# A change to a kernel

A Trainium2 kernel in Tile. Each change is traced through the code before it is run; then its result is given, and at the end why.

## The inputs

From the reference program:

~~~python
D_MODEL = 1024
BATCH = 1
SEQ = 512
DEPTH = 2
D_MIX = D_MODEL
W_GROUP = D_MIX // 4
HEAD_DIM = 64
ROT_DIM = HEAD_DIM // 4
ROPE_THETA = 500000.0
Q_BLOCK = 128
EPS = 1e-6
DSA_HEADS = W_GROUP // HEAD_DIM
IDX_HEADS = 8
IDX_DIM = 32
IDX_ROT = IDX_DIM // 4
DSA_TOPK = 256
NSA_HEADS = W_GROUP // HEAD_DIM
CMP_LEN = 32
CMP_STRIDE = 16
SLC_BLOCK = 64
SLC_TOPN = 16
WINDOW = 512
CONV_WIDTH = 3
POOL_GROUPS = 4
POOL_WINDOWS = (2, 4, 8, 16)
POOL_CH = W_GROUP // POOL_GROUPS
D_IN = sum(w for _, w in IN_SPLITS)
kernel_name = "hybrid_parallel_dsa_nsa_conv_pool"
take_rows = jax.vmap(lambda a, i: a[i])
_drawn_inputs = setup_inputs
def setup_inputs(seed: int = 0) -> dict:
    key = jax.random.key(seed)
    ks = jax.random.split(key, 11)
    f32 = jnp.float32
    x = jax.random.normal(ks[0], (BATCH, SEQ, D_MODEL), f32)
    norm_w = 1.0 + 0.1 * jax.random.normal(ks[1], (DEPTH, D_MODEL), f32)
    w_in = jax.random.normal(ks[2], (DEPTH, D_MODEL, D_IN), f32) * D_MODEL ** -0.5
    w_out = jax.random.normal(ks[3], (DEPTH, D_MIX, D_MODEL), f32) * D_MIX ** -0.5
    conv_w = jax.random.normal(ks[4], (DEPTH, CONV_WIDTH, W_GROUP), f32) * CONV_WIDTH ** -0.5
    pe_cmp = 0.02 * jax.random.normal(ks[5], (DEPTH, CMP_LEN, HEAD_DIM), f32)
    w_cmp_k = jax.random.normal(ks[6], (DEPTH, CMP_LEN * HEAD_DIM, HEAD_DIM), f32) * (CMP_LEN * HEAD_DIM) ** -0.5
    w_cmp_v = jax.random.normal(ks[7], (DEPTH, CMP_LEN * HEAD_DIM, HEAD_DIM), f32) * (CMP_LEN * HEAD_DIM) ** -0.5
    pool_w = jax.random.normal(ks[8], (DEPTH, POOL_GROUPS, POOL_CH, POOL_CH), f32) * POOL_CH ** -0.5
    pool_scale = 1.0 + 0.1 * jax.random.normal(ks[9], (DEPTH, W_GROUP), f32)
    final_norm_w = 1.0 + 0.1 * jax.random.normal(ks[10], (D_MODEL,), f32)
    return {"x": x, "norm_w": norm_w, "w_in": w_in, "w_out": w_out, "conv_w": conv_w,
            "pe_cmp": pe_cmp, "w_cmp_k": w_cmp_k, "w_cmp_v": w_cmp_v, "pool_w": pool_w,
            "pool_scale": pool_scale, "final_norm_w": final_norm_w}
def setup_inputs(seed=0):
    import zlib
    import numpy as np
    out = dict(_drawn_inputs(seed))
    spreads = {}
    factors = {'pe_cmp': 8.0}
    for name, (base, spread) in spreads.items():
        noise = np.random.default_rng([zlib.crc32(name.encode()), seed]).standard_normal(out[name].shape)
        drawn = base * np.exp(spread * noise) if base else spread * noise
        out[name] = __import__('jax').numpy.asarray(drawn.astype(out[name].dtype))
    for name, factor in factors.items():
        out[name] = (out[name] * factor).astype(out[name].dtype)
    return out
~~~

## The kernel

This version passes the check below. Parts that the changes do not touch are left out, as marked.

~~~python
import inspect
import re
from contextlib import ExitStack
import numpy as np
import concourse.bass as bass
import concourse.tile as tile
from concourse import mybir
from concourse._compat import with_exitstack
F32 = mybir.dt.float32
F32R = mybir.dt.float32r
BF16 = mybir.dt.bfloat16
AF = mybir.ActivationFunctionType
OP = mybir.AluOpType
AX = mybir.AxisListType
PSUM = bass.MemoryType.PSUM
P = 128
T = 512
NT = T // P
DM = 1024
KC = DM // P
DEPTH = 2
HD = 64
NH = 4
IH = 8
ID = 32
TOPK = 128
BIG = 10
# ... lines 28 to 35 stand in the diff
    def cs(pos, half):
        inv = (500000.0 ** (-np.arange(half) / half)).astype(np.float32)
        ang = (pos.astype(np.float32)[:, None] * inv[None, :]).astype(np.float64)
        c, s = np.cos(ang).astype(np.float32), np.sin(ang).astype(np.float32)
        return np.concatenate([c, c, -s, s], axis=1)
    for i in range(NT):
        pos = i * P + np.arange(P)
        tb[:, TB64 + 32 * i : TB64 + 32 * i + 32] = cs(pos, 8)
        tb[:, TB32 + 16 * i : TB32 + 16 * i + 16] = cs(pos, 4)
    tb[:32, TBC : TBC + 32] = cs(16 * np.arange(32) + 31, 8)
    for j in range(2):
        for h in range(2):
            w = (2, 4, 8, 16)[2 * j + h]
            rows = slice(64 * h, 64 * h + 64)
            tb[rows, TBN + 16 * j : TBN + 16 * j + 16] = 1.0 / np.minimum(np.arange(16) + 1, w)
            tb[rows, TBW + j] = 1.0 / w
    return tb
class View:
# ... lines 54 to 62 left out
    def bitcast(self, dt):
        return self._then(self.idx, "bitcast", (dt,), {})
    def to_broadcast(self, shape):
        return self._then(np.broadcast_to(self.idx, shape), "to_broadcast", (shape,), {})
    def rearrange(self, pattern, **sizes):
        def sides(s):
            return [t.strip("()").split() for t in re.findall(r"\([^)]*\)|\S+", s)]
        left, right = (sides(s) for s in pattern.split("->"))
        dims = {}
        for names, size in zip(left, self.shape):
            known = [sizes.get(n) for n in names]
            rest = size // int(np.prod([k for k in known if k]))
            dims.update((n, k if k else rest if len(names) > 1 else size) for n, k in zip(names, known))
        flat = [n for names in left for n in names]
        a = self.idx.reshape([dims[n] for n in flat])
        a = a.transpose([flat.index(n) for names in right for n in names])
        a = a.reshape([int(np.prod([dims[n] for n in names])) for names in right])
        return self._then(a, "rearrange", (pattern,), sizes)
    def region(self):
        n = self.tile.n
        rows = self.idx.reshape(self.idx.shape[0], -1)
        hit = np.zeros(n, bool)
        hit[rows[0] % n] = True
        return int(rows[0, 0]) // n, int(rows[-1, 0]) // n + 1, int.from_bytes(np.packbits(hit).tobytes(), "big")
# ... lines 87 to 93 left out
class Tile:
# ... lines 95 to 104 left out
    def real(self):
        if self.made is None:
# ... lines 107 to 109 left out
class Place:
    def __init__(self, pool, tag, bufs):
        self.pool, self.tag, self.bufs = pool, tag, bufs
# ... lines 113 to 115 left out
    def safe(self, t):
        for k, y in enumerate(self.waiting):
            if y is t:
                return True
            live = sum(1 for h in self.holds if h is not None and h.last >= y.first)
# ... lines 121 to 123 left out
    def tile(self, shape, dtype, name):
        t = Tile(self, shape, dtype, name)
        return t.view
# ... lines 127 to 139 left out
        self.tape, self.eng, self.real = tape, eng, real
# ... lines 141 to 144 left out
START = {"PE": 0, "DVE": 0, "ACT": 800, "POOL": 750, "SP": 800}
# ... lines 146 to 175 left out
class Tape:
# ... lines 177 to 183 left out
                        (("PE", nc.tensor), ("DVE", nc.vector), ("ACT", nc.scalar), ("POOL", nc.gpsimd),
                         ("SP", nc.sync))}
    def tile(self, pool, shape, dtype, name, tag, bufs=1):
        if tag not in self.places:
            self.places[tag] = Place(pool, tag, bufs)
        return self.places[tag].tile(shape, dtype, name)
    def staged(self, fn):
# ... lines 191 to 206 left out
    def record(self, eng, name, args, kw):
# ... lines 208 to 217 left out
        op.before = {}
# ... lines 219 to 228 left out
        for views, writes in ((op.ins, False), (op.outs, True)):
            for v in views:
                r0, r1, bits = v.region()
# ... lines 232 to 261 left out
    def cost(self, op):
# ... lines 263 to 269 left out
        if op.name == "dma_start":
            run = 4 * int(out.shape[-1] if out is not None else n)
            rows = n * (out.shape[0] if out is not None else P) * 4 // run
# ... lines 273 to 336 left out
    def schedule(self):
# ... lines 338 to 342 left out
        order = []
# ... lines 344 to 379 left out
        while len(order) < len(ops):
# ... lines 381 to 408 left out
            order.append(op)
            stale.add(e)
            for t in op.tiles:
                pl = t.place
                if t.slot is None:
# ... lines 414 to 425 left out
            for o in op.behind:
                o.left -= 1
                o.ready = max(o.ready, s + (occ if e == "PE" else op.dur + OWN[e]) if o.eng == e else s + op.seen + o.late)
# ... lines 429 to 432 left out
        return order
# ... lines 434 to 440 left out
    def play(self):
        order = self.schedule()
        for op in order:
            if op.group:
                op.kw["start"] = op.kw["stop"] = False
        for run, flag in ((order, "start"), (order[::-1], "stop")):
# ... lines 447 to 451 left out
        for op in order:
# ... lines 453 to 457 left out
def trunk(ctx: ExitStack, tc: tile.TileContext, x, norm_w, w_in, w_out, conv_w, pe_cmp, w_cmp_k, w_cmp_v,
          pool_w, pool_scale, final_norm_w, table, out):
    tape = Tape(tc.nc)
    x = x[0]
    out = out[0]
    V, S, G, PE, SP = (tape.engines[e] for e in ("DVE", "ACT", "POOL", "PE", "SP"))
    class Pool:
        def __init__(self, name, bufs, space=bass.MemoryType.SB):
            self.name, self.bufs = name, bufs
            self.real = ctx.enter_context(tc.tile_pool(name=name, bufs=1, space=space))
        def tile(self, shape, dtype, name, tag=None, bufs=None):
            return tape.tile(self, shape, dtype, name, tag or name, bufs or self.bufs)
# ... lines 470 to 472 left out
    wk = Pool("wk", 2)
    sm = Pool("sm", 4)
# ... lines 475 to 477 left out
    def nm(s):
        uid[0] += 1
        return f"{s}_{uid[0]}"
    def bank(tag, bufs):
        return pp.tile([P, 512], F32, name=nm(tag), tag=tag, bufs=bufs)
    def f(ap):
        return ap.bitcast(F32)
    def lo(eng, dst, src, hi):
        eng.tensor_sub(dst, src, f(hi))
    def load_w(src, segs, early=None, start=False):
        n = sum(c for _, c in segs)
        stage = res.tile([P, KC, 384], F32, name=nm("ws"), tag=early) if early else None
        @tape.staged
        def part(h):
            if early:
                st = stage[:, 2 * h : 2 * h + 2, :]
            else:
                st = wp.tile([P, 2, 384], F32, name=nm("st"), tag="st", bufs=4)
            o = 0
            for c0, c in segs:
                SP.dma_start(
                    st[:, :, o : o + c],
                    src[h * 256 : (h + 1) * 256, c0 : c0 + c].rearrange("(k p) c -> p k c", p=P))
                o += c
            if start:
                first_loads(h)
            wh = wp.tile([P, 2, 384], F32R, name=nm("wh"), tag="wh", bufs=6)
            wl = wp.tile([P, 2, 384], F32R, name=nm("wl"), tag="wl", bufs=6)
            S.activation(wh[:, :, :n], st[:, :, :n], AF.Copy)
            for k in range(2):
                lo(V if start and k else G, wl[:, k, :n], st[:, k, :n], wh[:, k, :n])
            return [(wh[:, k, :], wl[:, k, :]) for k in range(2)]
        return Weights(part, 2)
    def load_half(src, b, homes):
        @tape.staged
        def part(k):
            st = wp.tile([P, T], F32, name=nm("st"), tag="st", bufs=4)
            SP.dma_start(st, src[k * P : (k + 1) * P, half(b)])
            hi, lw = homes(k)
            S.activation(hi, st, AF.Copy)
            lo(G, lw, st, hi)
            return [(hi, lw)]
# ... lines 520 to 526 stand in the diff
            rh, rl = (v[:, c0 : c0 + n] for v in w[k])
            st, sp = k == order[0], k == order[-1]
# ... lines 529 to 534 stand in the diff
        for k in range(KC):
            lh, ll = (v[:, c0 : c0 + P] for v in w[k])
            PE.matmul(ps, lh, act[0][:, k, :], start=k == 0, stop=False)
            PE.matmul(ps, lh, act[1][:, k, :], start=False, stop=False)
            PE.matmul(ps, ll, act[0][:, k, :], start=False, stop=k == KC - 1)
        return ps
    def half(b):
        return slice(b * T, (b + 1) * T)
    def x_tile():
        return [wk.tile([P, T], F32, name=nm("x"), tag="big", bufs=BIG) for _ in range(2)]
    @tape.staged
    def load_x(xt, src, i):
        for b in range(2):
            SP.dma_start(xt[b], src[i * P : (i + 1) * P, half(b)])
    @tape.staged
    def load_g(eng, row):
        g = [wk.tile([P, T], F32, name=nm("g"), tag="rl", bufs=2) for _ in range(2)]
        for b in range(2):
# ... lines 553 to 559 stand in the diff
    V.memset(ident, 0.0)
    G.affine_select(ident, ident, pattern=[[-1, P]], compare_op=OP.not_equal, fill=1.0, base=0, channel_multiplier=1)
    @tape.staged
    def warm():
        idle = bank("tr", 3)
        for _ in range(WARM):
            PE.transpose(idle[:, :P], ident, ident)
    warm()
    @tape.staged
    def spread():
        pg = bank("tr", 3)
        PE.transpose(pg[:, 0:KC], g_row, ident[0:KC, 0:KC])
        g_col = res.tile([P, KC], F32, name="g_col", tag="sgb")
        V.tensor_copy(g_col, pg[:, 0:KC])
        g = [bank("s", 2) for _ in range(2)]
        for k in range(KC):
            PE.transpose(g[k // 4][:, k % 4 * P : (k % 4 + 1) * P], g_col[:, k : k + 1].to_broadcast([P, P]), ident)
        return g
    g_first = spread()
    tab = const.tile([P, TBL], F32, name="tab")
    mask = const.tile([P, T], F32, name="mask")
    hide = const.tile([P, P], F32, name="hide")
    cbias = const.tile([P, NT, 32], F32, name="cbias")
# ... lines 583 to 588 left out
        return t[:, :, 0], t
    mhalf = const.tile([P, 1], F32, name="mhalf")
    G.memset(mhalf, -0.5)
    far = const.tile([P, 1], F32, name="far")
    G.memset(far, -NEG)
    cw = const.tile([P, DEPTH, 3, 2], F32, name="cw")
    psc = const.tile([P, DEPTH, 2], F32, name="psc")
    gcol = const.tile([P, DEPTH - 1, KC], F32, name="gcol")
    pw = [const.tile([P, DEPTH, 2, P], F32R, name=f"pw{s}") for s in range(2)]
    e_spread = [const.tile([P, NH, P], F32R, name=f"es{s}") for s in range(2)]
# ... lines 599 to 605 stand in the diff
            G.memset(mask, 0.0)
            G.affine_select(mask[:, 384:], mask[:, 384:], pattern=[[-1, P]], compare_op=OP.is_ge, fill=NEG, base=0,
                            channel_multiplier=1)
    @tape.staged
    def late_constants():
        G.memset(cbias, 0.0)
        G.memset(cval, 1.0)
        G.memset(hide, 0.0)
        G.affine_select(hide, hide, pattern=[[-1, P]], compare_op=OP.is_ge, fill=-NEG, base=0, channel_multiplier=1)
        G.affine_select(cbias, cbias, pattern=[[P, NT], [-16, 32]], compare_op=OP.is_ge, fill=NEG, base=-31,
                        channel_multiplier=1)
        G.affine_select(cval, cval, pattern=[[-16, 32]], compare_op=OP.is_ge, fill=0.0, base=-31, channel_multiplier=1)
        for t_ in guarded:
            G.memset(t_[:, :, 1:2], 1.0e-30)
        for t_ in e_spread:
            for o_ in range(2):
                G.memset(f(t_)[HD * o_ : HD * o_ + HD, 1 - o_ :: 2, :], 0.0)
    @tape.staged
    def channel_constants():
        st = wp.tile([P, DEPTH, 2, P], F32, name=nm("st"), tag="st", bufs=4)
        G.memset(st, 0.0)
        for l in range(DEPTH):
            for j in range(2):
                SP.dma_start(cw[:, l, :, j], conv_w[l, :, j * P : (j + 1) * P].rearrange("t p -> p t"))
                for h in range(2):
                    SP.dma_start(st[64 * h : 64 * h + 64, l, j, 64 * h : 64 * h + 64], pool_w[l, 2 * j + h])
# ... lines 632 to 634 left out
        S.activation(pw[0], st, AF.Copy)
        lo(G, pw[1], st, pw[0])
    def mean_sq(xp, acc, last=True):
        junk = wk.tile([P, T], BF16, name=nm("junk"), tag="acc", bufs=3)
        ss = sm.tile([P, 1], F32, name=nm("ss"), tag="ss", bufs=10)
        if last and acc is not None:
            V.tensor_tensor_reduce(out=junk[:, : xp.shape[-1]], in0=xp, in1=xp, scale=1.0 / DM, scalar=acc, op0=OP.mult,
                                   op1=OP.add, accum_out=ss)
            return ss
        S.activation(junk[:, : xp.shape[-1]], xp, AF.Square, scale=DM**-0.5, accum_out=ss)
# ... lines 645 to 651 stand in the diff
            V.tensor_tensor_reduce(out=junk[b], in0=xt[b], in1=xt[b], scale=1.0 / DM, scalar=part[0] if b else EPS,
                                   op0=OP.mult, op1=OP.add, accum_out=part[b])
        ms = part[1]
        G.tensor_tensor(ms, ms, mhalf, OP.pow)
        y = norm_out()
        @tape.staged
        def quarter(q):
            b, c = q // 2, slice(q % 2 * 256, q % 2 * 256 + 256)
            V.scalar_tensor_tensor(y[b][:, c], xt[b][:, c], ms, g[b][:, c], op0=OP.mult, op1=OP.mult)
            ps = bank("tr", 3)
            for j in range(2):
# ... lines 663 to 669 stand in the diff
            quarter(q)
    def norm_out():
        return [wk.tile([P, T], F32, name=nm("xn"), tag=t, bufs=NT) for t in ("qa", "qb")]
    def rms(xt, g, ms=None):
        if ms is None:
            for b in range(2):
                ms = mean_sq(xt[b], ms, False)
        G.tensor_tensor(ms, ms, mhalf, OP.pow)
        y = norm_out()
        for b in range(2):
            if g is None:
                S.activation(y[b], xt[b], AF.Copy, scale=ms)
            else:
                V.scalar_tensor_tensor(y[b], xt[b], ms, g[b], op0=OP.mult, op1=OP.mult)
        return y
    @tape.staged
    def norm_tile(i, xt, g, hT, ms=None, col=None):
        xn = rms(xt, g, ms)
        ts = slice(i * P, (i + 1) * P)
        for b in range(2):
            ps = bank("tr", 3)
            for c in range(4):
                PE.transpose(ps[:, c * P : (c + 1) * P], xn[b][:, c * P : (c + 1) * P], ident)
            p3 = ps.rearrange("p (c t) -> p c t", c=4)
            if col is not None:
                V.tensor_mul(p3, p3, col[:, 4 * b : 4 * b + 4, None].to_broadcast([P, 4, P]))
            S.activation(hT[0][:, 4 * b : 4 * b + 4, ts], p3, AF.Copy)
# ... lines 697 to 703 stand in the diff
        eng.tensor_mul(t1, z[:, :, 0:r], bc(0, r))
        eng.tensor_mul(t2[:, :, 0:half], z[:, :, half:r], bc(r, half))
        eng.tensor_mul(t2[:, :, half:r], z[:, :, 0:half], bc(r + half, half))
        eng.tensor_add(z[:, :, 0:r], t1, t2)
    def pipeline(tasks, depth=4):
        active = []
        more = True
        while more or active:
            if more and len(active) < depth:
                t = next(tasks, None)
                if t is None:
                    more = False
                else:
                    active.append(t)
            active = [t for t in active if next(t, t) is not t]
# ... lines 719 to 725 stand in the diff
        win = w_in[l]
        def tk(i):
# ... lines 728 to 746 stand in the diff
                q = qiT[j // 2][:, j % 2, :, :]
                r = slice(ID * j, ID * j + ID)
# ... lines 749 to 755 stand in the diff
            for h in range(IH):
                ps = bank("s", 2)
                PE.matmul(ps[:, :n], qiT[h % 4 // 2][0:96, h % 2, h // 4, :], kiT[:, :n], start=True, stop=True)
                S.activation(ps[:, :n], ps[:, :n], AF.Relu)
                V.scalar_tensor_tensor(a[:, :n], ps[:, :n], wi[i][:, h : h + 1],
                                       a[:, :n] if h else mask[:, T - n :], op0=OP.mult, op1=OP.add)
                if h == 3:
                    yield
        @tape.staged
        def topk(i):
            n = P * (i + 1)
            a = acc[i][:, :n]
            m8 = sm.tile([P, 8], F32, name=nm("m8"), tag="m8", bufs=2)
# ... lines 769 to 771 left out
            S.activation(a, a, AF.Relu, scale=1.0e-8, bias=far)
        qT = {}
        kTA = [res.tile([P, T], F32R, name=nm("kTA"), tag=f"kTA{s}") for s in range(2)]
        vA = res.tile([P, NT, P], F32R, name=nm("vA"), tag="vA")
        kTB = [res.tile([P, 2, 32 + T], F32R, name=nm("kTB"), tag=f"kTB{s}") for s in range(2)]
        vB = res.tile([P, NT, 2, P], F32R, name=nm("vB"), tag="vB")
        gate = {}
        def stack_q(m, i, pq):
            q = wk.tile([P, NH, P], F32R, name=nm("q" + m), tag="q" + m, bufs=NT)
            p3 = pq[:, 0 : 2 * P].rearrange("p (a t) -> p a t", a=2)
            for e in range(2):
                r, o = slice(HD * e, HD * e + HD), slice(HD - HD * e, P - HD * e)
                S.activation(q[r, e::2, :], p3[r], AF.Copy)
# ... lines 785 to 817 stand in the diff
            ps = bank("mm", 2)
            lin_tok(ps, hT, i, w, 0, 268)
            yield
            kv = ps[:, 0:256].rearrange("p (b s d) -> p b s d", b=2, s=2)
            z = wk.tile([P, P], F32, name=nm("z"), tag="ph", bufs=3)
            S.activation(z.rearrange("p (b d) -> p b d", b=2), kv[:, :, 0, :], AF.Copy)
            S.activation(vB[:, i, :, 0:HD], kv[:, :, 1, :], AF.Copy)
            lo(V, vB[:, i, :, HD:P], kv[:, :, 1, :], vB[:, i, :, 0:HD])
            gt = sm.tile([P, NH, 3], F32, name=nm("gt"), tag="gt", bufs=NT)
            S.activation(gt.rearrange("p h b -> p (h b)"), ps[:, 256:268], AF.Tanh, scale=0.5)
            G.tensor_scalar(gt, gt, 1.0, 0.5, op0=OP.add, op1=OP.mult)
            gate[i] = gt
            rope(G, z.rearrange("p (h d) -> p h d", d=HD), 2, 8, tab[:, TB64 + 32 * i : TB64 + 32 * i + 32])
            yield
            pk = bank("tr", 3)
            PE.transpose(pk[:, 0:P], z, ident)
            kh, kl = (kTB[s][:, :, 32 + i * P : 32 + (i + 1) * P] for s in range(2))
            for b in range(2):
                r, o = slice(HD * b, HD * b + HD), slice(HD - HD * b, P - HD * b)
                for rows in (r, o):
                    S.activation(kh[rows, b, :], pk[r, 0:P], AF.Copy)
                for rows in (r, o):
                    lo(V, kl[rows, b, :], pk[r, 0:P], kh[r, b, :])
# ... lines 841 to 853 stand in the diff
            for a in range(2):
                PE.transpose(pq[:, a * P : (a + 1) * P], z[:, a * P : (a + 1) * P], ident)
            stack_q("b", i, pq)
        kcT = [kTB[s][:, 1, 0:32] for s in range(2)]
        for s in range(2):
            G.memset(f(kTB[s][:, 0, 0:32]), 0.0)
        vc = res.tile([P, P], F32R, name=nm("vc"), tag="vc")
        @tape.staged
        def compress(w):
            ps = lin_ch(hT, w, 0)
            pe = sm.tile([P, 16], F32, name=nm("pe"), tag="pe", bufs=1)
            for s in range(2):
                SP.dma_start(pe[HD * s : HD * s + HD], pe_cmp[l, 16 * s : 16 * s + 16, :].rearrange("t d -> d t"))
            us = []
            for s in range(2):
                u = wk.tile([P, T], F32, name=nm("u"), tag="cd", bufs=4)
                r = ps[HD * s : HD * s + HD, :]
                S.activation(u[0:HD, :], r, AF.Copy)
                S.activation(u[HD:P, 0:496], r[:, 16:512], AF.Copy)
                G.memset(u[HD:P, 496:512], 0.0)
                u3 = u.rearrange("p (n t) -> p n t", t=16)
                G.tensor_add(u3, u3, pe[:, None, :].to_broadcast([P, 32, 16]))
                us.append(u)
            return us
        @tape.staged
        def compressed(us):
            wts = []
            for q in range(2):
                for wsrc in (w_cmp_k, w_cmp_v):
                    wt = wp.tile([P, 8, HD], F32, name=nm("st"), tag="st", bufs=4)
                    for b in range(2):
                        r0 = b * 1024 + q * 512
                        SP.dma_start(wt[HD * b : HD * b + HD],
                                     wsrc[l, r0 : r0 + 512, :].rearrange("(t d) e -> d t e", d=HD))
                    wts.append(wt)
            pc = bank("tr", 3)
            before = None
            for t in range(16):
                for s in range(2):
                    op = PE.matmul(pc[32 * s : 32 * s + 32, 0:HD], us[s][:, t::16], wts[2 * (t // 8) + s][:, t % 8, :],
# ... lines 894 to 897 left out
            z = wk.tile([32, 2, HD], F32, name=nm("zc"), tag="om", bufs=1)
            S.activation(z, pc[0:32, None, 0:HD].to_broadcast([32, 2, HD]), AF.Copy)
            S.activation(vc[32:HD, 0:HD], pc[32:HD, 0:HD], AF.Copy)
            lo(V, vc[32:HD, HD:P], pc[32:HD, 0:HD], vc[32:HD, 0:HD])
            S.activation(vc[0:32], f(vc[32:HD]), AF.Copy)
            S.activation(vc[HD:P], f(vc[0:HD]), AF.Copy)
            rope(G, z, 2, 8, tab[0:32, TBC : TBC + 32], rows=32)
            pk = bank("tr", 3)
            PE.transpose(pk[:, 0:32], z.rearrange("p a d -> p (a d)"), ident[0:32, 0:32])
            S.activation(kcT[0], pk[:, 0:32], AF.Copy)
            lo(V, kcT[1], pk[:, 0:32], kcT[0])
        sg = {}
        @tape.staged
        def gates(m, j, w, c0):
            ps = lin_ch(hT, w, c0)
            if j == 0:
                sg[m] = res.tile([P, 2, T], F32, name=nm("sg"), tag="sg" + m)
            S.activation(sg[m][:, j, :], ps, AF.Tanh, scale=0.5)
            V.scalar_tensor_tensor(sg[m][:, j, :], sg[m][:, j, :], 1.0, ps, op0=OP.add, op1=OP.mult)
        @tape.staged
        def probs(m, i, kT, bias, gcol, cmp=None, sc=None):
# ... lines 919 to 922 left out
            big = [wk.tile([P, per, T // per], F32, name=nm("pb"), tag="big", bufs=BIG) for _ in range(NH // per)]
            pb = [big[h // per][:, h % per, :n] for h in range(NH)]
            mn = sm.tile([P, NH], F32, name=nm("mn"), tag="mn")
            rs, rg = sums()
            @tape.staged
            def head(h):
                p = pb[h]
                ps = bank("s", 2)
                PE.matmul(ps[:, : c + n], qT[m, i][:, h, :], kT[0][:, : c + n], start=True, stop=False)
                PE.matmul(ps[:, : c + n], qT[m, i][:, h, :], kT[1][:, : c + n], start=False, stop=True)
                if sc is not None:
                    o = sc[:, 32 * h : 32 * h + 32]
                    PE.matmul(o, qT[m, i][:, h, :], kcT[0], start=True, stop=False)
                    PE.matmul(o, qT[m, i][:, h, :], kcT[1], start=False, stop=True)
                if cmp:
                    cmp(h, ps[:, 0:32])
                V.tensor_tensor_reduce(out=p, in0=ps[:, c : c + n], in1=bias, scale=-0.125 if gcol else 0.125, scalar=3.0e38,
                                       op0=OP.add, op1=OP.min, accum_out=mn[:, h : h + 1])
                S.activation(p, p, AF.Exp, scale=-1.0, bias=mn[:, h : h + 1], accum_out=rs[:, h : h + 1])
            for h in range(NH):
                head(h)
            rs = sm.tile([P, NH], F32, name=nm("rs"), tag="rs")
            inverse(rs, rg)
            for h in range(NH):
                p = pb[h]
                if gcol is None:
                    G.tensor_scalar(p, p, rs[:, h : h + 1], 0.0, op0=OP.mult, op1=OP.add)
                else:
                    G.tensor_scalar(p, p, rs[:, h : h + 1], gate[i][:, h, gcol : gcol + 1], op0=OP.mult, op1=OP.mult)
            return pb
        @tape.staged
        def probs_joint(cmp):
            pb = [[], []]
            mn = [sm.tile([P, NH], F32, name=nm("mn"), tag="mn") for _ in range(2)]
            both = [sums() for _ in range(2)]
            rs = [r for r, _ in both]
            for b in range(2):
                big = [wk.tile([P, 2, T // 2], F32, name=nm("pb"), tag="big", bufs=BIG) for _ in range(2)]
                pb[b] = [big[h // 2][:, h % 2, :P] for h in range(NH)]
            @tape.staged
            def head(h):
                ps = bank("s", 2)
                p3 = ps[:, 0:320].rearrange("p (b n) -> p b n", b=2)
                PE.matmul(p3, qT["b", 0][:, h, :], kTB[0][:, :, 0:160], start=True, stop=False)
                PE.matmul(p3, qT["b", 0][:, h, :], kTB[1][:, :, 0:160], start=False, stop=True)
# ... lines 968 to 988 left out
        def pv(po, pb, i, vt, first, last):
            @tape.staged
            def keys(k):
# ... lines 992 to 994 left out
                ph = wk.tile([P, T], F32R, name=nm("ph"), tag="ph", bufs=3)
# ... lines 996 to 1021 left out
        def att_b(i):
# ... lines 1023 to 1025 left out
            mx = sm.tile([P, NH], F32, name=nm("mx"), tag="mx", bufs=2)
            @tape.staged
            def cmp(h, sc):
                V.tensor_add(e[:, h, :], sc, cbias[:, i, :])
            po = bank("pv", 1)
            if i == 0:
                pb = probs_joint(cmp)
                pv(po, pb[1], i, lambda k: vB[:, k, 1, :], True, False)
                cmp_probs(i, e, mx)
                pv(po, pb[0], i, lambda k: vB[:, k, 0, :], False, False)
# ... lines 1036 to 1039 left out
            sc = None if joint else bank("tr", 3)
            pb = probs("b", i, [k[:, 1, 0 if joint else 32 :] for k in kTB], mask[:, T - n :], 2,
                       cmp if joint else None, sc)
            if not joint:
                V.tensor_add(e, sc[:, 0:P].rearrange("p (h n) -> p h n", h=NH),
                             cbias[:, i, None, :].to_broadcast([P, NH, 32]))
            pv(po, pb, i, lambda k: vB[:, k, 1, :], True, False)
            cmp_probs(i, e, mx)
            att_rest(i, e, es, po)
        @tape.staged
        def cmp_probs(i, e, mx):
            V.tensor_reduce(mx, e, axis=AX.X, op=OP.max)
            G.tensor_sub(e, e, mx[:, :, None].to_broadcast([P, NH, 32]))
            S.activation(e, e, AF.Exp, scale=0.125)
            if i == 0:
                G.tensor_mul(e, e, cval[:, None, :].to_broadcast([P, NH, 32]))
            rs, rg = sums()
            V.tensor_reduce(rs, e, axis=AX.X, op=OP.add)
            inverse(mx, rg)
            G.tensor_mul(mx, mx, gate[i][:, :, 0])
            G.tensor_mul(e, e, mx[:, :, None].to_broadcast([P, NH, 32]))
        def att_rest(i, e, es, po):
            n = P * (i + 1)
            pb = probs("b", i, [k[:, 0, 32:] for k in kTB], mask[:, T - n :], 1)
            pv(po, pb, i, lambda k: vB[:, k, 0, :], False, False)
            cmp_pv(i, e, es, po)
            finish("b", i, po, 2)
        @tape.staged
        def cmp_pv(i, e, es, po):
            el = wk.tile([P, NH, 2, 32], F32, name=nm("el"), tag="om", bufs=1)
            S.activation(el[:, :, 0, :].bitcast(F32R), e, AF.Copy)
            G.tensor_sub(el[:, :, 1, :], e, el[:, :, 0, :])
            pt = bank("tr", 3)
            for c in range(2):
                PE.transpose(pt[:, c * P : (c + 1) * P], el[:, 2 * c : 2 * c + 2].rearrange("p h s n -> p (h s n)"), ident)
            p3 = pt[:, 0 : 2 * P].rearrange("p (c t) -> p c t", c=2)
            for o in range(2):
                r = slice(HD * o, HD * o + HD)
                S.activation(es[r, o::2, :], p3[r], AF.Copy)
            PE.matmul(po, vc, es.rearrange("p h t -> p (h t)"), start=False, stop=True)
        def cd(s="cd"):
            return wk.tile([P, T], F32, name=nm(s), tag="cd", bufs=4)
        def mixed(c, y):
            S.activation(mT[0][:, c, :], y, AF.Copy)
            lo(V, mT[1][:, c, :], y, mT[0][:, c, :])
        def silu2(ps, t, y):
            S.activation(t, ps, AF.Tanh, scale=0.5)
            V.scalar_tensor_tensor(y, t, 1.0, ps, op0=OP.add, op1=OP.mult)
        y_c = {}
        @tape.staged
        def conv(j, w):
            pb = lin_ch(hT, w, 0)
            b = cd()
            S.activation(b, pb, AF.Copy, scale=0.5)
            p = lin_ch(hT, w, P)
            u = cd()
            S.activation(u, p, AF.Copy)
            p = lin_ch(hT, w, 2 * P)
            V.tensor_mul(p, u, p)
            y = cd()
            S.activation(y, p, AF.Copy, scale=cw[:, l, 2, j : j + 1])
            V.scalar_tensor_tensor(y[:, 1:], p[:, : T - 1], cw[:, l, 1, j : j + 1], y[:, 1:], op0=OP.mult, op1=OP.add)
            yp = bank("tr", 3)
            S.activation(yp[:, 0:2], y[:, 0:2], AF.Copy)
            V.scalar_tensor_tensor(yp[:, 2:], p[:, : T - 2], cw[:, l, 0, j : j + 1], y[:, 2:], op0=OP.mult, op1=OP.add)
            V.tensor_mul(b, yp, b)
            y_c[j] = b
        @tape.staged
        def conv_gate_pool(j, w):
            ps = lin_ch(hT, w, 0)
# ... lines 1110 to 1113 left out
            ps = lin_ch(hT, w, P)
            u, a, b = cd(), cd(), cd()
            S.activation(u, ps, AF.Copy, scale=0.5)
# ... lines 1117 to 1119 left out
            al, up, dn = slice(0, P), slice(HD, P), slice(0, HD)
            shift_add(a, u, 1, al)
            if j == 0:
                shift_add(b, a, 2, up)
            else:
                shift_add(b, a, 2, al)
                shift_add(a, b, 4, al)
                shift_add(b, a, 8, up)
            pb = bank("tr", 3)
            S.activation(pb[dn], a[dn], AF.Copy)
            S.activation(pb[up], b[up], AF.Copy)
            V.tensor_mul(pb[:, 0:16], pb[:, 0:16], tab[:, TBN + 16 * j : TBN + 16 * j + 16])
            V.tensor_sub(pb[:, 0:16], pb[:, 0:16], u[:, 0:16])
            V.scalar_tensor_tensor(pb[:, 16:], pb[:, 16:], tab[:, TBW + j : TBW + j + 1], u[:, 16:], op0=OP.mult,
                                   op1=OP.subtract)
            ah, al_ = (wk.tile([P, T], F32R, name=nm("ap"), tag="cd", bufs=4) for _ in range(2))
            S.activation(ah, pb, AF.Copy)
            lo(V, al_, pb, ah)
            ps = lin_ch(hT, w, 2 * P)
            silu2(ps, b, b)
            pm = bank("tr", 3)
            PE.matmul(pm, pw[0][:, l, j, :], ah, start=True, stop=False)
            PE.matmul(pm, pw[0][:, l, j, :], al_, start=False, stop=False)
# ... lines 1143 to 1165 stand in the diff
        mT += [res.tile([P, KC, T], F32R, name=nm("mT"), tag=f"mT{s}") for s in range(2)]
        w = load_w(win, [(B_KC, P), (A_GATE, 256)])
        cmp_in = compress(w)
        gates("a", 0, w, P)
        gates("a", 1, w, 2 * P)
        compressed(cmp_in)
        if l == 0:
            channel_constants()
        w = load_w(win, [(B_GATE, 256)])
        gates("b", 0, w, 0)
# ... lines 1176 to 1185 left out
        w = load_w(win, [(C_B, P), (C_B + 256, P), (C_B + 512, P)])
        conv(0, w)
        att_a(2)
        w = load_w(win, [(C_B + P, P), (C_B + P + 256, P), (C_B + P + 512, P)])
        conv(1, w)
        w = load_w(win, [(C_GATE + P, P), (C_GATE + P + 256, P), (C_GATE + P + 512, P)])
        conv_gate_pool(1, w)
        w = load_w(win, [(C_GATE, P), (C_GATE + 256, P), (C_GATE + 512, P)])
        conv_gate_pool(0, w)
        att_a(3)
        xn = [x_tile() for _ in range(NT)]
        for i in range(NT):
            load_x(xn[i], xsrc, i)
        ms = [None] * NT
        fin = l + 1 == DEPTH
        g = load_g(SP, final_norm_w[None, :]) if fin else None
        y = [norm_out() if fin else None for _ in range(NT)]
        @tape.staged
        def out_tile(i, w, b):
            n = T // 2 if fin and b and i == NT - 1 else T
            for c in range(0, T, n):
                ps = bank("mm", 2)
                lin_tok(ps, mT, i, w, c, n, KORD)
# ... lines 1209 to 1215 left out
        @tape.staged
        def store(i):
# ... lines 1218 to 1221 left out
            G.tensor_tensor(ms[i], ms[i], mhalf, OP.pow)
            V.tensor_scalar(y[i][0], y[i][0], ms[i], None, op0=OP.mult)
            SP.dma_start(out[i * P : (i + 1) * P, half(0)], y[i][0])
            S.activation(y[i][1], y[i][1], AF.Copy, scale=ms[i])
            S.dma_start(out[i * P : (i + 1) * P, half(1)], y[i][1])
        def home(pool, tag, bufs=1):
            return pool.tile([P, T], F32R, name=nm("w"), tag=tag, bufs=bufs)
        def homes_0(k):
            if k in KORD[6:]:
                return home(wk, "cd", 4), home(wk, "cd", 4)
            return home(wp, "wh", 6), home(wp, "wl", 6)
        spare = {}
        def homes_1(k):
# ... lines 1235 to 1239 left out
            if j < 4:
                return [home(res, t) for t in (("kTA0", "kTA1"), ("vA", "kiT"))[j - 2]]
            return home(wp, "wh", 6), home(wp, "wl", 6)
        for b, homes in enumerate((homes_0, homes_1)):
            w = load_half(w_out[l], b, homes)
            if b and not fin:
                w_next = first_group(l + 1)
                hT_next = new_hT()
            for i in range(NT):
                out_tile(i, w, b)
                if b:
                    store(i)
                    if i and not fin:
                        norm_tile(i - 1, xn[i - 1], None, hT_next, ms[i - 1], gcol[:, l, :])
        if not fin:
            norm_tile(NT - 1, xn[NT - 1], None, hT_next, ms[NT - 1], gcol[:, l, :])
# ... lines 1256 to 1265 stand in the diff
    with tc.manual_schedule():
        tape.play()
_INS = ["x", "norm_w", "w_in", "w_out", "conv_w", "pe_cmp", "w_cmp_k", "w_cmp_v", "pool_w", "pool_scale",
        "final_norm_w"]
_OUTS = [((1, 512, 1024), "float32")]
def kernel(**inputs):
    import concourse.bacc as _bacc
    from concourse.bass_utils import run_bass_kernel_spmd as _run
    nc = _bacc.Bacc("TRN2", target_bir_lowering=False, num_devices=1, dynamic_dma_scratch_size=1024)
# ... lines 1275 to 1287 left out
~~~

## The check

Each version is built for the chip and then run in the instruction-level simulator with its race detector on. The run must end, and the outputs must be finite and agree with the reference within bounds. A version can fail by a data race, a semaphore race, a deadlock, NaN or inf, wrong values, a read of memory that it has not written, or a refusal by the build. The simulator fills memory that was never written with NaN and refuses most reads of bytes that still belong to an earlier tile. Tile gives a tile its slot at its first write; tiles of one tag take their slots in the order in which the code first writes them, while other ready work may be reordered; a deadlock over slots is found when the kernel is built.

## Change 1, to the kernel above

~~~diff
--- before.py
+++ after.py
@@ -28,8 +28,9 @@
 WARM = 40
 NEG = -1.0e30
 MARK = -3.0e38
+FIRST = (1, 2, 0, 3)
 EPS = 1.0e-6
-A_Q, A_V, A_QI, A_KI, A_GATE, B_Q, B_KC, B_KS, B_GATE, C_B, C_GATE = 0, 320, 384, 640, 680, 936, 1192, 1320, 1588, 1844, 2612
+A_Q, A_QI, A_GATE, B_Q, B_KC, B_KS, B_GATE, C_B, C_GATE = 0, 384, 680, 936, 1192, 1320, 1588, 1844, 2612
 TB64, TB32, TBC, TBN, TBW, TBL = 0, 128, 192, 224, 256, 258
 def shape_table():
     tb = np.zeros((P, TBL), np.float32)
@@ -520,7 +521,7 @@
         return Weights(part, 1)
     KORD = (4, 5, 6, 7, 0, 1, 2, 3)
     @tape.staged
-    def lin_tok(ps, act, i, w, c0, n, order=range(KC)):
+    def lin_tok(ps, act, i, w, c0, n, order=range(KC), beside=(None,)):
         ts = slice(i * P, (i + 1) * P)
         order = list(order)
         for k in order:
@@ -529,6 +530,13 @@
             PE.matmul(ps[:, :n], act[0][:, k, ts], rh, start=st, stop=False)
             PE.matmul(ps[:, :n], act[0][:, k, ts], rl, start=False, stop=False)
             PE.matmul(ps[:, :n], act[1][:, k, ts], rh, start=False, stop=sp)
+            if beside[0] is not None:
+                w2, c2, n2, o = beside
+                rh, rl = (v[:, c2 : c2 + n2] for v in w2[k])
+                o = o[:, :n2]
+                PE.matmul(o, act[0][:, k, ts], rh, start=st, stop=False)
+                PE.matmul(o, act[0][:, k, ts], rl, start=False, stop=False)
+                PE.matmul(o, act[1][:, k, ts], rh, start=False, stop=sp)
     @tape.staged
     def lin_ch(act, w, c0):
         ps = bank("mm", 2)
@@ -553,7 +561,7 @@
             eng.dma_start(g[b], row[:, half(b)].to_broadcast([P, T]))
         return g
     xt0 = [x_tile() for _ in range(NT)]
-    load_x(xt0[0], x, 0)
+    load_x(xt0[FIRST[0]], x, FIRST[0])
     g_row = res.tile([KC, P], F32, name="g_row", tag="sga")
     S.dma_start(g_row, norm_w[0].rearrange("(k p) -> k p", p=P))
     ident = const.tile([P, P], F32, name="ident")
@@ -599,7 +607,7 @@
     x1d = dp.tile([T, DM], F32, name="x1d")
     def first_loads(h):
         if h:
-            load_x(xt0[h], x, h)
+            load_x(xt0[FIRST[h]], x, FIRST[h])
         if h == 1:
             SP.dma_start(tab, table)
         if h == 3:
@@ -645,7 +653,7 @@
         G.tensor_scalar(ss, ss, 1.0, EPS if acc is None else acc, op0=OP.mult, op1=OP.add)
         return ss
     @tape.staged
-    def norm_first(xt, g, hT):
+    def norm_first(i, xt, g, hT):
         part = [sm.tile([P, 1], F32, name=nm("ss"), tag="ss", bufs=10) for _ in range(2)]
         junk = [wk.tile([P, T], BF16, name=nm("junk"), tag="acc", bufs=3) for _ in range(2)]
         for b in range(2):
@@ -663,7 +671,7 @@
                 o = c.start + j * P
                 PE.transpose(ps[:, j * P : (j + 1) * P], y[b][:, o : o + P], ident)
             p3 = ps[:, 0:256].rearrange("p (c t) -> p c t", c=2)
-            hi, lw = (h[:, 2 * q : 2 * q + 2, 0:P] for h in hT)
+            hi, lw = (h[:, 2 * q : 2 * q + 2, i * P : (i + 1) * P] for h in hT)
             S.activation(hi, p3, AF.Copy)
             lo(V, lw, p3, hi)
         for q in range(4):
@@ -697,7 +705,7 @@
             lo(V, hT[1][:, 4 * b : 4 * b + 4, ts], p3, hT[0][:, 4 * b : 4 * b + 4, ts])
     def rope(eng, z, n, half, tb, rows=P):
         r = 2 * half
-        t1, t2 = (sm.tile([P, 80], F32, name=nm(t), tag=t, bufs=2) for t in ("r1", "r2"))
+        t1, t2 = (sm.tile([P, 96], F32, name=nm(t), tag=t, bufs=2) for t in ("r1", "r2"))
         t1, t2 = (t[:rows, : n * r].rearrange("p (n r) -> p n r", r=r) for t in (t1, t2))
         def bc(a, m):
             return tb[:, a : a + m][:, None, :].to_broadcast([rows, n, m])
@@ -719,7 +727,7 @@
     def new_hT():
         return [res.tile([P, KC, T], F32R, name=nm("hT"), tag=f"hT{s}") for s in range(2)]
     def first_group(l):
-        return load_w(w_in[l], [(A_Q, 320), (A_KI, 40)], start=l == 0)
+        return load_w(w_in[l], [(A_QI, 296)], start=l == 0)
     def layer(l, hT, w_first, norm):
         xsrc = x if l == 0 else x1d
         mT = []
@@ -728,19 +736,34 @@
             return slice(i * P, (i + 1) * P)
         kiT = res.tile([96, T], F32R, name=nm("kiT"), tag="kiT")
         wi = {}
+        qx = {}
         acc = {}
+        def index_key(z):
+            kk = z[:, ID : 4 * ID]
+            hi = kk.bitcast(F32R)
+            S.activation(hi.rearrange("p (a d) -> p a d", d=ID)[:, 0::2, :],
+                         z[:, None, 0:ID].to_broadcast([P, 2, ID]), AF.Copy)
+            G.tensor_sub(kk[:, ID : 2 * ID], z[:, 0:ID], kk[:, 0:ID])
+            return kk
+        def index_rope(z, n, i):
+            rope(G, z.rearrange("p (h d) -> p h d", d=ID), n, 4, tab[:, TB32 + 16 * i : TB32 + 16 * i + 16])
         @tape.staged
         def group_idx(i, w):
             ps = bank("mm", 2)
-            lin_tok(ps, hT, i, w, 0, 256)
+            lin_tok(ps, hT, i, w, 0, 296)
             yield
-            z = wk.tile([P, 256], F32, name=nm("z"), tag="ph", bufs=3)
-            S.activation(z, ps[:, :256], AF.Copy)
-            rope(G, z.rearrange("p (h d) -> p h d", d=ID), IH, 4, tab[:, TB32 + 16 * i : TB32 + 16 * i + 16])
+            z = wk.tile([P, 384], F32, name=nm("z"), tag="ph", bufs=3)
+            S.activation(z[:, 0:288], ps[:, 0:288], AF.Copy)
+            wi[i] = sm.tile([P, IH], F32, name=nm("wi"), tag="wi")
+            V.tensor_scalar(wi[i], ps[:, 288:296], 1.0 / 16.0, None, op0=OP.mult)
+            index_rope(z[:, 0:288], IH + 1, i)
+            kk = index_key(z[:, 256:384])
             yield
             pq = bank("tr", 3)
+            PE.transpose(pq[0:96, 2 * P : 3 * P], kk, ident)
             for c in range(2):
                 PE.transpose(pq[:, c * P : (c + 1) * P], z[:, c * P : (c + 1) * P], ident)
+            S.activation(kiT[:, tk(i)], pq[0:96, 2 * P : 3 * P], AF.Copy)
             p3 = pq[:, 0 : 2 * P].rearrange("p (c t) -> p c t", c=2)
             qiT = [wk.tile([P, 2, 2, P], F32R, name=nm("qiT"), tag="big", bufs=BIG) for _ in range(2)]
             for j in range(4):
@@ -749,7 +772,10 @@
                 S.activation(q[0:ID], p3[r], AF.Copy)
                 S.activation(q[ID : 2 * ID], p3[r], AF.Copy)
                 lo(V, q[2 * ID : 3 * ID], p3[r], q[0:ID])
-            yield
+            qx[i] = qiT
+        @tape.staged
+        def index_scores(i):
+            qiT = qx[i]
             n = P * (i + 1)
             a = wk.tile([P, T], F32, name=nm("acc"), tag="acc", bufs=3)
             acc[i] = a
@@ -785,33 +811,32 @@
                 lo(V, q[o, e::2, :], p3[r], q[r, e::2, :])
             qT[m, i] = q
         @tape.staged
-        def group_a(i, w):
+        def group_a(i, w, w_key):
             ps = bank("mm", 2)
-            lin_tok(ps, hT, i, w, 0, 360)
+            pi = bank("pv", 1) if i == 0 else None
+            lin_tok(ps, hT, i, w, 0, 384, beside=(w_key, 256, ID, pi))
             yield
             z = wk.tile([P, 384], F32, name=nm("z"), tag="ph", bufs=3)
-            zk = sm.tile([P, 1, ID], F32, name=nm("zk"), tag="zk", bufs=2)
-            S.activation(zk[:, 0, :], ps[:, 320:352], AF.Copy)
             S.activation(z[:, 0:320], ps[:, 0:320], AF.Copy)
-            if i:
-                wi[i] = sm.tile([P, IH], F32, name=nm("wi"), tag="wi")
-                V.tensor_scalar(wi[i], ps[:, 352:360], 1.0 / 16.0, None, op0=OP.mult)
-            rope(G, zk, 1, 4, tab[:, TB32 + 16 * i : TB32 + 16 * i + 16])
-            S.activation(z[:, 320:352].bitcast(F32R), zk[:, 0, :], AF.Copy)
-            G.tensor_sub(z[:, 352:384], zk[:, 0, :], z[:, 320:352])
-            rope(G, z[:, 0:320].rearrange("p (h d) -> p h d", d=HD), 5, 8, tab[:, TB64 + 32 * i : TB64 + 32 * i + 32])
+            S.activation(z[:, 320:384], ps[:, 256:320], AF.Copy)
+            S.activation(vA[:, i, 0:HD], ps[:, 320:384], AF.Copy)
+            lo(V, vA[:, i, HD:P], ps[:, 320:384], vA[:, i, 0:HD])
+            if i == 0:
+                zk = wk.tile([P, 4 * ID], F32, name=nm("z"), tag="ph", bufs=3)
+                S.activation(zk[:, 0:ID], pi[:, 0:ID], AF.Copy)
+                index_rope(zk[:, 0:ID], 1, i)
+                kk = index_key(zk)
+            rope(G, z.rearrange("p (h d) -> p h d", d=HD), 6, 8, tab[:, TB64 + 32 * i : TB64 + 32 * i + 32])
             yield
             pq = bank("tr", 3)
+            if i == 0:
+                PE.transpose(pq[0:96, 3 * P :], kk, ident)
+                S.activation(kiT[:, tk(i)], pq[0:96, 3 * P :], AF.Copy)
             for a in range(3):
                 PE.transpose(pq[:, a * P : (a + 1) * P], z[:, a * P : (a + 1) * P], ident)
-            dn, up = slice(0, HD), slice(HD, P)
-            S.activation(kiT[64:96, tk(i)], pq[64:96, 2 * P : 3 * P], AF.Copy)
-            S.activation(kiT[dn, tk(i)], pq[up, 2 * P : 3 * P], AF.Copy)
-            for rows in (dn, up):
-                S.activation(kTA[0][rows, tk(i)], pq[dn, 2 * P : 3 * P], AF.Copy, scale=-1.0)
-            for rows in (dn, up):
-                V.scalar_tensor_tensor(kTA[1][rows, tk(i)], pq[dn, 2 * P : 3 * P], -1.0, f(kTA[0][dn, tk(i)]), op0=OP.mult,
-                                       op1=OP.subtract)
+            S.activation(kTA[0][:, tk(i)], pq[:, 2 * P : 3 * P], AF.Copy, scale=-1.0)
+            V.scalar_tensor_tensor(kTA[1][:, tk(i)], pq[:, 2 * P : 3 * P], -1.0, f(kTA[0][:, tk(i)]), op0=OP.mult,
+                                   op1=OP.subtract)
             stack_q("a", i, pq)
         @tape.staged
         def group_bk(i, w):
@@ -841,13 +866,11 @@
         @tape.staged
         def group_bq(i, w):
             ps = bank("mm", 2)
-            lin_tok(ps, hT, i, w, 0, 320)
+            lin_tok(ps, hT, i, w, 0, 256)
             yield
-            S.activation(vA[:, i, 0:HD], ps[:, 256:320], AF.Copy)
-            lo(V, vA[:, i, HD:P], ps[:, 256:320], vA[:, i, 0:HD])
-            z = wk.tile([P, 384], F32, name=nm("z"), tag="ph", bufs=3)
-            S.activation(z[:, 0:256], ps[:, 0:256], AF.Copy)
-            rope(G, z[:, 0:256].rearrange("p (h d) -> p h d", d=HD), 4, 8,
+            z = wk.tile([P, 256], F32, name=nm("z"), tag="ph", bufs=3)
+            S.activation(z, ps[:, 0:256], AF.Copy)
+            rope(G, z.rearrange("p (h d) -> p h d", d=HD), 4, 8,
                  tab[:, TB64 + 32 * i : TB64 + 32 * i + 32])
             yield
             pq = bank("tr", 3)
@@ -1143,23 +1166,26 @@
             PE.matmul(pm, pw[1][:, l, j, :], ah, start=False, stop=True)
             V.scalar_tensor_tensor(pm, pm, psc[:, l, j : j + 1], b, op0=OP.mult, op1=OP.mult)
             mixed(6 + j, pm)
-        def norm_a(i, w):
+        def norm_then(i, task):
             if norm:
                 norm(i)
                 yield
-            yield from group_a(i, w)
+            yield from task
         def projections():
-            for i in range(NT):
-                yield norm_a(i, w_first)
-            w = load_w(win, [(A_QI, 256)], early=None if l else "mT0")
+            for i in (1, 2, 3):
+                yield norm_then(i, group_idx(i, w_first))
+            w = load_w(win, [(A_Q, 384)], early=None if l else "mT0")
+            yield norm_then(0, group_a(0, w, w_first))
             for i in range(1, NT):
-                yield group_idx(i, w)
+                yield group_a(i, w, None)
+            for i in range(1, NT):
+                yield index_scores(i)
             w = load_w(win, [(B_KS, 268)], early=None if l else "mT1")
             for i in range(NT):
                 yield group_bk(i, w)
             if l == 0:
                 late_constants()
-            w = load_w(win, [(B_Q, 256), (A_V, HD)])
+            w = load_w(win, [(B_Q, 256)])
             for i in range(NT):
                 yield group_bq(i, w)
         pipeline(projections())
@@ -1256,10 +1282,10 @@
             return hT_next, w_next, None
     hT0 = new_hT()
     def first_norm(i):
-        if i:
+        if i != FIRST[0]:
             norm_tile(i, xt0[i], g_first, hT0)
         else:
-            norm_first(xt0[0], g_first, hT0)
+            norm_first(i, xt0[i], g_first, hT0)
     st = hT0, first_group(0), first_norm
     for l in range(DEPTH):
         st = layer(l, *st)
~~~

### Trace

1. Hunks in order.
- Constants: `FIRST = (1, 2, 0, 3)` is new; `A_V` and `A_KI` are removed.
- `lin_tok`: gains `beside`, a second matmul set into another bank.
- First `load_x` and `first_loads`: now ordered by `FIRST` (tag "big").
- `norm_first`: takes `i` and writes hT columns `i * P`.
- `rope`: scratch grows from 80 to 96 columns (r1, r2).
- `first_group`: one segment, `(A_QI, 296)`.
- `group_idx`: computes queries, key and head weights; fills kiT and `qx`; scores move to `index_scores`.
- `group_a`: 384 columns, writes kTA and vA, and for tile 0 the index key through a "pv" bank.
- `group_bq`: loses V.
- `projections`: new task order, with `norm_then`.
- `first_norm`: tests `FIRST[0]`.

2. Columns. A_Q=0, A_QI=384, A_GATE=680. The old values put V at 320..383, the key at 640..671 and head weights at 672..679. `[(A_QI, 296)]` covers 384..679: local 0..255 queries, 256..287 key, 288..295 weights. `group_idx` reads `ps[:, 0:288]` and `ps[:, 288:296]`, which match. `[(A_Q, 384)]` gives q 0..255, k 256..319, V 320..383, matching the reads in `group_a`. `beside=(w_key, 256, ID, pi)` picks 256..287 of the first group, the key. The removed names have no other printed use; a use in the omitted lines cannot be seen.

3. Is x loaded before each norm? `load_x(xt0[FIRST[0]], ...)` loads tile 1. `first_loads` gives h=1: tile 2 and `tab`; h=2: tile 0; h=3: tile 3 and the mask. With parts made on first use, round 1 of `pipeline` records norm(1), round 2 records the matmuls of `group_idx(1)` (all four parts, so all loads) and then norm(2). Round 3 records norm(3), round 4 norm(0). Every load precedes its reader. `first_norm` sends i=1 to `norm_first`, which writes hT 128..255; the others go through `norm_tile`. All four hT columns are covered.

4. Weight slots: wh and wl have `bufs=6`, and each group needs four tiles. Group_a(0) reads both groups, eight tiles. Is that a deadlock? Weights is left out, but the passing code made its second group in layer 0 while `group_a(3)` still had first-group reads to record; eager parts would have needed eight of six slots there too. That shows parts made on indexing. In group_a(0), k=0 makes part 0 (fifth slot) and k=2 part 1 (sixth). k=4 makes part 2, needing the slot of first-group part 0, whose last reads are `w2[0]` and `w2[1]`, recorded at k=0 and k=1. k=6 likewise needs first-group part 1, last read at k=3. The idx reads for tiles 1, 2 and 3 precede that. No cycle appears.

5. Tag "ph", three slots, layer 0. R3 idx1.z; R4 idx1 transposes, idx2.z; R5 idx2 transposes, idx3.z, a0 and a1 matmuls; R6 idx3 transposes, a0 z and zk, a1.z; R7 a0 and a1 transposes, a2.z. The peak is a0.z, zk and a1.z, exactly three, with idx3.z's last read recorded before a1.z. Layer 1 without norms: R5 holds a0.z and zk, and a1.z arrives in R6 after a0's transposes. It fits.

6. Tag "mm", two slots: idx1, idx2, idx3, a0, a1, a2. At R5 idx3.z is evacuated before a1's matmuls are recorded, and a0's slot comes from idx2, evacuated in R4. At R6 a0.z precedes a2. The "pv" bank: `pi` is read by one copy in a0, and `po` comes much later. PSUM remains 2+3+2+1 = 8 banks.

7. Tag "big", ten slots. Eight hold x; qiT(1) takes two; qiT(2) takes those of x tile 1 after norm(1), qiT(3) those of tile 2. Six qiT tiles survive until `index_scores`, and no other big allocation is printed before that. In layer 1 the eight `xn` tiles have their last readers recorded in layer 0. Tag "acc" still has three accumulators at most, after the junk tiles. The "s" banks with g are last read by norm(0) in R4; scores begin in R8.

8. Is kiT complete before scores? Tiles 1..3 come from `group_idx`, tile 0 from a0 in R7. The first `index_scores(1)` enters in R8 and reads `kiT[:, :256]`. `wi[1..3]` and `qx[1..3]` exist by then, and the mask was recorded in step 3.

9. Index key layout. In `group_idx`, `z[:, 256:384]` goes to `index_key`: `kk` is columns 288..383. The rearrange has three blocks of 32; `0::2` writes blocks 0 and 2 with the rounded key, and block 1 gets `z - kk[:, 0:ID]`, the low part. All 96 columns are written before the transpose. kiT rows are hi, lo, hi against qiT rows hi, hi, lo: hi·hi + hi·lo + lo·hi. The old copies produced the same row order. For zk, columns 0..31 are written, roped, then 32..127 filled. The transpose of [128, 96] gives [96, 128], as the destination is.

10. Rope: `n * r` is 9·8 = 72 and 6·16 = 96, inside 96. Scratch grows 64 B × 2 tags × 2 slots = 256 B, and the removed `zk` tag gave back 128 B × 2 = 256 B.

11. kTA. z 256..319 and 320..383 both hold k, each written from `ps[:, 256:320]`. The six-head rope rotates both equally, so the third transpose yields k on rows 0..63 and 64..127. `kTA[0] = -pq`, `kTA[1] = -pq - kTA[0]`, full height: the old values on both halves. The Vector op has one PSUM and one SBUF input.

12. Bank `pq` in a0: the key transpose goes to 384..511, ACT reads it, and PE then writes 0..383 of the same bank. Is it a collision? The columns are disjoint, and the Trainium skill's page "PSUM — Partial Sum Buffer" makes same bank × quadrant access by two engines an error. Tile's tracker serialises any same-bank pair of two engines in a tensor, in emitted order, so the pair is ordered. The later transposes clear bits, not data. `pi` and `ps` occupy different banks, so interleaved groups do not clear each other; the flags that `play` reassigns are partly unseen.

13. vA for all four i is written in `group_a`, before any attention, and `group_bq` keeps 0..255 only. Staging for 384 columns fits the `[P, KC, 384]` tile under "mT0". Matmul widths 296, 384 and 32 fit one bank.

14. `norm_then(i, task)`: the generator is passed before it is run. `group_idx` generators were already handed to `pipeline` unrun, so laziness is consistent. `index_scores` contains a `yield` and is a generator as well.

15. Weighing. No printed line gives a fault. The riskiest access is the second group's part 2 in group_a(0), which takes a slot that first-group part 0 must leave. It is closed by the ascending `for k in order` in `lin_tok`, where `w2[0]` and `w2[1]` are read before `w[4]` is made. What remains is the unseen slot logic of the tape, which could turn tight tags into a deadlock. The forecast is a pass.

Verdict before the run: it passes the check (chance of passing: 86 in 100).

### Result

The version passed the check.

## Why change 1 passed

A near version read memory that it had not written, or went out of bounds:

~~~text
RuntimeError: Attempt to read data for sbuf tensor kiT_15_501 (id: 109) accessed memory that's partially uninitialized
~~~

From that version to this one:

~~~diff
--- before.py
+++ after.py
@@ -532,7 +532,7 @@
             PE.matmul(ps[:, :n], act[1][:, k, ts], rh, start=False, stop=sp)
             if beside[0] is not None:
-                w2, c2, n2 = beside
+                w2, c2, n2, o = beside
                 rh, rl = (v[:, c2 : c2 + n2] for v in w2[k])
-                o = ps[:, n : n + n2]
+                o = o[:, :n2]
                 PE.matmul(o, act[0][:, k, ts], rh, start=st, stop=False)
                 PE.matmul(o, act[0][:, k, ts], rl, start=False, stop=False)
@@ -737,4 +737,5 @@
         kiT = res.tile([96, T], F32R, name=nm("kiT"), tag="kiT")
         wi = {}
+        qx = {}
         acc = {}
         def index_key(z):
@@ -772,5 +773,8 @@
                 S.activation(q[ID : 2 * ID], p3[r], AF.Copy)
                 lo(V, q[2 * ID : 3 * ID], p3[r], q[0:ID])
-            yield
+            qx[i] = qiT
+        @tape.staged
+        def index_scores(i):
+            qiT = qx[i]
             n = P * (i + 1)
             a = wk.tile([P, T], F32, name=nm("acc"), tag="acc", bufs=3)
@@ -810,5 +814,6 @@
         def group_a(i, w, w_key):
             ps = bank("mm", 2)
-            lin_tok(ps, hT, i, w, 0, 384, beside=(w_key, 256, ID))
+            pi = bank("pv", 1) if i == 0 else None
+            lin_tok(ps, hT, i, w, 0, 384, beside=(w_key, 256, ID, pi))
             yield
             z = wk.tile([P, 384], F32, name=nm("z"), tag="ph", bufs=3)
@@ -819,5 +824,5 @@
             if i == 0:
                 zk = wk.tile([P, 4 * ID], F32, name=nm("z"), tag="ph", bufs=3)
-                S.activation(zk[:, 0:ID], ps[:, 384 : 384 + ID], AF.Copy)
+                S.activation(zk[:, 0:ID], pi[:, 0:ID], AF.Copy)
                 index_rope(zk[:, 0:ID], 1, i)
                 kk = index_key(zk)
@@ -1174,4 +1179,6 @@
             for i in range(1, NT):
                 yield group_a(i, w, None)
+            for i in range(1, NT):
+                yield index_scores(i)
             w = load_w(win, [(B_KS, 268)], early=None if l else "mT1")
             for i in range(NT):
~~~

The fragile place is `kiT`. Its columns 0 to 127 now come from `group_a(0, w, w_first)`, while tiles 1, 2 and 3 write theirs in `group_idx`. Every score matmul reads `kiT[:, :n]` with n of 256 or more, so it needs the tile-0 columns.

The passing version keeps this right by storing `qx[i] = qiT` and yielding `index_scores(i)` only after all the `group_a` tasks. Recounted for layer 0, tile 0's copy into `kiT` is recorded in round 7 of `pipeline`, and `index_scores(1)` starts in round 8.

The near version had a bare `yield` there, with the scores still inside `group_idx`. Its tile 1 would record norm, matmuls, z and transposes in rounds 1 to 4 and the scores in rounds 5 and 6 (they yield once at `h == 3`), ahead of the round-7 write. A read recorded before its writer takes no dependency on it. The 128 leading columns were therefore unwritten, which fits "sbuf tensor kiT_15_501" and "partially uninitialized". The message names the tensor but not the reading instruction; the tile-1 score matmul is the likely one.

The deciding rule, that a read must follow the write of all its bytes, comes from the message and the check; the order comes from the code.

The trace in hindsight. The forecast was right. Step 8 decided it: tile 0's key in R7, scores "enters in R8". Both rounds recount correctly. Step 15 ranked the weight slots as riskiest, although the near version broke on the `kiT` order that step 8 had closed. Steps 4 and 14 rested on left-out code (`Weights`, `staged`), step 12 partly on the unseen lines of `play`. The pass settles the slot deadlock doubt of steps 4 and 15 for the build, and shows that the reassigned flags gave right values in the simulator. Behaviour on a chip: not run.

To carry over. When a change moves the producer of one slice of a shared tile into a later pipeline task, count the rounds and check that every read spanning that slice is recorded after the new producer.
